# A change to a kernel

A Trainium2 kernel in raw Bass. Each change is traced through the code before it is run; then its result is given, and at the end why.

## The inputs

From the reference program:

~~~python
D_MODEL = 1024
BATCH = 1
SEQ = 1024
DEPTH = 1
DEC_BATCH = 1
DEC_SEQ = 512
PAST_LEN = 128
D_MIX = D_MODEL
HEAD_DIM = 64
CONV_W = 3 * D_MIX // 8
FOURIER_W = D_MIX // 4
SGU_W = D_MIX - CONV_W - FOURIER_W
CONV_HEADS = CONV_W // HEAD_DIM
FOURIER_GROUPS = FOURIER_W // HEAD_DIM
SGU_HEADS = SGU_W // HEAD_DIM
CONV_K = 3
CHUNK = 128
IN_W = 3 * CONV_W + FOURIER_W + 2 * SGU_W
SPLITS = (CONV_W, 2 * CONV_W, 3 * CONV_W, 3 * CONV_W + FOURIER_W, 3 * CONV_W + FOURIER_W + SGU_W)
N_EXPERTS = 16
CAPACITY_FACTOR = 2
D_EXPERT = D_MODEL
N_MOD = 6
EPS = 1e-6
kernel_name = 'hybrid_parallel_conv_fourier_sgu_ec_moe_encoder'
_drawn_inputs = setup_inputs
def setup_inputs(seed: int = 0) -> dict:
    key = jax.random.key(seed)
    ks = jax.random.split(key, 24)
    nrm = jax.random.normal
    f32 = jnp.float32
    return {
        'x_prompt': nrm(ks[0], (BATCH, SEQ, D_MODEL), f32),
        'x_sample': nrm(ks[1], (DEC_BATCH, DEC_SEQ, D_MODEL), f32),
        'c_prompt': nrm(ks[2], (BATCH, D_MODEL), f32),
        'c_sample': nrm(ks[3], (DEC_BATCH, D_MODEL), f32),
        'w_ada': nrm(ks[4], (DEPTH, D_MODEL, N_MOD * D_MODEL), f32) * (0.5 * D_MODEL ** -0.5),
        'b_ada': nrm(ks[5], (DEPTH, N_MOD * D_MODEL), f32) * 0.02,
        'g_mix': 1.0 + 0.02 * nrm(ks[6], (DEPTH, D_MODEL), f32),
        'w_in': nrm(ks[7], (DEPTH, D_MODEL, IN_W), f32) * D_MODEL ** -0.5,
        'conv_w': nrm(ks[8], (DEPTH, CONV_K, CONV_W), f32) * CONV_K ** -0.5,
        'g_sgu': 1.0 + 0.02 * nrm(ks[9], (DEPTH, SGU_W), f32),
        'w_spatial': nrm(ks[10], (DEPTH, SGU_HEADS, CHUNK, CHUNK), f32) * CHUNK ** -0.5,
        'b_spatial': 1.0 + 0.02 * nrm(ks[11], (DEPTH, SGU_HEADS, CHUNK), f32),
        'g_grp': 1.0 + 0.02 * nrm(ks[12], (DEPTH, D_MIX), f32),
        'w_out': nrm(ks[13], (DEPTH, D_MIX, D_MODEL), f32) * D_MIX ** -0.5,
        'g_ffn': 1.0 + 0.02 * nrm(ks[14], (DEPTH, D_MODEL), f32),
        'w_router': nrm(ks[15], (DEPTH, D_MODEL, N_EXPERTS), f32) * D_MODEL ** -0.5,
        'w_gate': nrm(ks[16], (DEPTH, N_EXPERTS, D_MODEL, D_EXPERT), f32) * D_MODEL ** -0.5,
        'w_up': nrm(ks[17], (DEPTH, N_EXPERTS, D_MODEL, D_EXPERT), f32) * D_MODEL ** -0.5,
        'w_down': nrm(ks[18], (DEPTH, N_EXPERTS, D_EXPERT, D_MODEL), f32) * D_EXPERT ** -0.5,
        'g_final': 1.0 + 0.02 * nrm(ks[19], (D_MODEL,), f32),
    }
def setup_inputs(seed=0):
    import zlib
    import numpy as np
    out = dict(_drawn_inputs(seed))
    spreads = {}
    factors = {'g_mix': 5.952,
     'g_sgu': 8.0,
     'b_spatial': 8.0,
     'g_grp': 8.0,
     'g_ffn': 8.0,
     'g_final': 2.829}
    for name, (base, spread) in spreads.items():
        noise = np.random.default_rng([zlib.crc32(name.encode()), seed]).standard_normal(out[name].shape)
        drawn = base * np.exp(spread * noise) if base else spread * noise
        out[name] = __import__('jax').numpy.asarray(drawn.astype(out[name].dtype))
    for name, factor in factors.items():
        out[name] = (out[name] * factor).astype(out[name].dtype)
    return out
~~~

## The kernel

This version passes the check below. Parts that the changes do not touch are left out, as marked.

~~~python
import itertools
import numpy as np
import concourse.bass as bass
from concourse import mybir
P = 128
D = 1024
KB = D // P
W = (1024, 512)
BASE = (0, W[0])
TOK = sum(W)
NT = TOK // P
GT = 4
# ... lines 13 to 16 left out
CONV_W, FOUR_W, SGU_W = 384, 256, 384
HD = 64
N_SGU = SGU_W // HD
COL = {"zb": 0, "zc": CONV_W, "za": 2 * CONV_W, "zf": 3 * CONV_W, "zu": 3 * CONV_W + FOUR_W,
# ... lines 21 to 24 left out
CAP = CAP_P + CAP_S
CAPS = (CAP_P, CAP_S)
AW = 256
N_ADA = 4
RS, SR = 3, 4
# ... lines 30 to 32 left out
SPL = 6
# ... lines 34 to 40 left out
V_C, V_GMIX, V_GGRP, V_CONV, V_GSGU, V_N = 0, 16, 24, 32, 41, 44
IDX_TILE = 2
HALF_AT = 32
NORMS = (2, 0, 1)
BLOCKS = (range(0, 3), range(3, 5), range(5, 8))
SPLIT_ORDER = [b for k in NORMS for b in BLOCKS[k]]
ROUTER = {2: (("tokens", 5), ("blocks", 6)), 3: (("logits", 6),), 4: (("tokens", 6), ("blocks", 7)), 5: (("logits", 7),),
          6: (("tokens", 7),)}
SOFTMAX_STEP, AFF_STEP = 6, 8
# ... lines 50 to 68 stand in the diff
    out = []
    for s in range(2):
        for kind, i in z_steps(s):
            if kind == "ada":
                out.append(("ada", i))
            elif kind in COL:
                out.append(("wi", s, kind, i))
                if s == 0 and (kind, i) in WO_AHEAD:
                    out.append(("wo", WO_AHEAD[kind, i]))
# ... lines 78 to 82 left out
def bank_events():
# ... lines 84 to 88 left out
    def job(*key):
        opened(*key)
        filled(*key)
# ... lines 92 to 103 left out
    for kind, i in FIRST:
# ... lines 105 to 107 left out
    for kind, i in FIRST:
        opened(kind, 0, i, 1)
    job("mod", 1)
    x_blocks(0, 0, 4, 8)
    x_blocks(0, 1, 4, 6)
    for kind, i in FIRST:
        filled(kind, 0, i, 0)
    x_blocks(0, 1, 6, 8)
    for kind, i in FIRST:
        filled(kind, 0, i, 1)
# ... lines 118 to 127 stand in the diff
                        job("ab", s, par, q)
            elif kind == "vt":
                for g in range(NG[s]):
                    job("vt", s, i, g)
            elif kind == "sv":
                for b in range(3):
                    for g in range(NG[s]):
                        job("sv", s, b, g)
            elif kind == "ssq":
                job("ssq", s, i)
# ... lines 138 to 216 left out
    home, before, user, now_open, left = {}, {}, {}, set(), {b: -1 for b in range(8)}
# ... lines 218 to 226 left out
        elif key in ADA_HALF:
# ... lines 228 to 257 left out
def encoder_kernel(nc, a, y_p, y_s):
    K = 1024
    base = (nc.sbuf_base + 63) // 64 * 64
    def at(name, offset, shape, dt=F32):
        return nc.alloc_sbuf_tensor_at(name, [P] + shape, dt, offset=base + int(offset))
    def pair(name, offsets, shape, dt=F32):
        return [at(f"{name}{s}", offsets[s] * K, shape(W[s]), dt) for s in range(2)]
    hT = pair("hT", (0, 32), lambda w: [2, KB, w], F32R)
# ... lines 266 to 272 stand in the diff
    wo = at("wo", 96 * K, [KB, 2, D], F32R)
    xg = pair("xg", (128, 0), lambda w: [w // GW, GT, D])
    ht_a = [[at(f"ht_a{s}{n}", o * K, [GW]) for n, o in enumerate(offs)] for s, offs in enumerate(((160, 162), (176, 178)))]
# ... lines 276 to 288 left out
    wraw = at("wraw", 184 * K, [RS, D])
# ... lines 290 to 326 left out
    def small(name, shape, dt=F32):
        t = at(name, top[0], shape, dt)
        n = 4
        for x in shape:
            n *= x
        top[0] += (n + 31) // 32 * 32
        return t
# ... lines 334 to 337 left out
    VT = small("VT", [V_N])
    silc = small("silc", [16])
    modT = small("modT", [2, 2, 4, 2])
    gsm = small("gsm", [2, 2, 2, 2])
    ssx = small("ssx", [NT])
    rsx = small("rsx", [NT])
    ssv = small("ssv", [NT])
    rsy = small("rsy", [NT, 3])
    ss2 = small("ss2", [NT])
    rs2 = small("rs2", [NT])
    ssf = small("ssf", [NT])
    rsf = small("rsf", [NT])
    sel = small("sel", [NE])
# ... lines 351 to 356 stand in the diff
    rowg = small("rowg", [2, NE], U32)
    halfrow = small("halfrow", [1])
    rowy = small("rowy", [1], U32)
    ssr = small("ssr", [2])
    gcur = small("gcur", [2])
    icur = small("icur", [2], U32)
    iscat = small("iscat", [2], U32)
    smax = small("smax", [TL[0], 1])
    ssh = small("ssh", [2])
    tick = small("tick", [2])
    assert base + top[0] <= nc.sbuf_usable_end, (base + top[0], nc.sbuf_usable_end)
    ps = nc.alloc_psum_tensor("ps", [P, 8, GW], F32)
# ... lines 369 to 373 left out
    def sems(*names):
        return [sem(n) for n in names]
# ... lines 376 to 379 left out
    home, before = bank_plan(events)
# ... lines 381 to 386 left out
    bank_filled = sem("bank_filled")
    drained = {"act": sem("bank_drained_by_act"), "dve": sem("bank_drained_by_dve"),
               "dve_sums": sem("bank_of_sums_drained"), "dve_mod": sem("bank_of_mod_drained")}
    def wait_filled(eng, *key):
        eng.wait_ge(bank_filled, index[key] + 1)
    def wait_drained(eng, *key):
        eng.wait_ge(drained[drainer[key]], nth[key])
    def bank(*key):
        return ps[:, home[key], :]
    def ada_bank(*key):
        return bank(*key)[:, AW * ADA_HALF[key]:AW * (ADA_HALF[key] + 1)]
# ... lines 398 to 402 left out
    raw_n = {c: n for n, c in enumerate(stream)}
    split_n = {c: n for n, c in enumerate(c for c in stream if c[0] in ("wi", "wo"))}
    ring = [c for c in stream if c[0] == "wi"]
    ring_n = {c: n for n, c in enumerate(ring)}
# ... lines 407 to 413 stand in the diff
    def wait_used(eng, c):
        wait_filled(eng, c[2], c[1], c[3], NG[c[1]] - 1)
    def split_may_go(c, ahead):
        if ahead[0] == "wo":
            return raw_n[ahead] <= raw_n[c] + 1
        early = ring_n[ahead] < ring_n[c] + SR and ahead[1] == c[1]
        return early and all(x[0] != "ada" for x in stream[raw_n[c]:raw_n[ahead] - RS + 1])
# ... lines 421 to 425 left out
            wait_filled(eng, "lg", *((s, t - 1) if t else (s - 1, TL[s - 1] - 1)))
    def wait_lgt_free(eng, s, t):
# ... lines 428 to 434 stand in the diff
    mod_out = [sem(f"mod_out{i}") for i in range(2)]
    xr_in = [sem(f"xr_in{i}") for i in range(2)]
# ... lines 437 to 439 left out
    xe_in, scattered, late_rounds = sems("xe_in", "scattered", "late_rounds")
    sp_tick, pool_tick = sems("sp_tick", "pool_tick")
    dve_step, act_step = sems("dve_step", "act_step")
    ones_set, silw_zero, silc_ready, silw_ready = sems("ones_set", "silw_zero", "silc_ready", "silw_ready")
    ssx_ready, var_x, std_x, xn_ready = sems("ssx_ready", "var_x", "std_x", "xn_ready")
    gsm_ready, ht_mod, hT_hi, hT_lo = sems("gsm_ready", "ht_mod", "hT_hi", "hT_lo")
    var_v, std_v, v_ready, conv_done = sems("var_v", "std_v", "v_ready", "conv_done")
    y_hi, y_lo, sq_done, sq_added, std_y, rsy_ready = sems("y_hi", "y_lo", "sq_done", "sq_added", "std_y", "rsy_ready")
    gsf_ready, x2_ready, ss2_ready, std_2, h2_ready, h2_first, x2_first, half_sum = sems(
        "gsf_ready", "x2_ready", "ss2_ready", "std_2", "h2_ready", "h2_first", "x2_first", "half_sum")
    sel_ready, wrt_in, exp_in, exp_out, aff_ready, topk_ready, routed = sems(
        "sel_ready", "wrt_in", "exp_in", "exp_out", "aff_ready", "topk_ready", "routed")
    w_hi, w_split = sems("w_hi", "w_split")
    t_filled, t_hi, t_lo = sems("t_filled", "t_hi", "t_lo")
    gu_filled, lo_copied, gu_summed = sems("gu_filled", "lo_copied", "gu_summed")
    silu_done, hid_done, hid_hi, hid_lo = sems("silu_done", "hid_done", "hid_hi", "hid_lo")
    d_used, ysl_copied, ye_sum, ye_ready, ye_free = sems("d_used", "ysl_copied", "ye_sum", "ye_ready", "ye_free")
    gate_cur, idx_cur, first_rows, prompt_in, prompt_hi, prompt_lo = sems(
        "gate_cur", "idx_cur", "first_rows", "prompt_in", "prompt_hi", "prompt_lo")
    ssf_ready, var_f, std_f, rsf_ready, fin_ready = sems("ssf_ready", "var_f", "std_f", "rsf_ready", "fin_ready")
    accg_in, rows_sum, ssr_ready, var_r, std_r, rows_ready, rows_out, root_set = sems(
# ... lines 461 to 486 left out
    with nc.Block() as block:
        @block.sync
        def _(sp):
# ... lines 490 to 495 left out
            def load_stream(n):
                c = stream[n]
                if n >= RS:
                    last = stream[n - RS]
# ... lines 500 to 509 stand in the diff
                if c[0] == "ada":
                    j, k = c[1] // KB, c[1] % KB
                    src = w_ada[P * k:P * (k + 1), D * (2 + j):D * (3 + j)]
                elif c[0] == "wi":
                    col = COL[c[2]] + P * c[3]
                    src = w_in[:, col:col + P].rearrange("(k p) n -> p k n", p=P)
                    slot = slot.rearrange("p (k n) -> p k n", k=KB)
                elif c[0] == "wo":
# ... lines 518 to 522 left out
                sp.dma_start(slot, src).then_inc(ws_in[n % RS], 16)
# ... lines 524 to 606 left out
        @block.gpsimd
        def _(pool):
            pool.memset(ones[:, :], 1.0).then_inc(ones_set, 1)
# ... lines 610 to 632 stand in the diff
                pool.tensor_copy(icur[:, :], rowg[:, :, bass.ds(e, 1)].rearrange("p a b -> p (a b)")
                                 ).then_inc(idx_cur, 1)
                pool.wait_ge(idx_cur, copies)
# ... lines 636 to 640 left out
            def scatter(e, copies):
# ... lines 642 to 646 left out
                pool.indirect_dma_start(acc_d, bass.IndirectOffsetOnAxis(ap=iscat[:, 0:1], axis=0), ye[:, 0, :],
                                        None, compute_op=ALU.add).then_inc(scattered, 16)
                pool.indirect_dma_start(acc_d, bass.IndirectOffsetOnAxis(ap=iscat[0:CAP_S, 1:2], axis=0),
                                        ye[0:CAP_S, 1, :], None, compute_op=ALU.add).then_inc(scattered, 16)
# ... lines 651 to 690 left out
        def _(act):
# ... lines 692 to 697 left out
            def drain(ins, *key):
                assert drainer[key] == "act"
                ins.then_inc(drained["act"], 1)
            def split_hi(c):
                n = raw_n[c]
                act.wait_ge(ws_in[n % RS], 16 * (n // RS + 1))
# ... lines 704 to 719 left out
                act.activation(dst, wraw[:, n % RS, :], ACT.Copy).then_inc(ws_hi, 1)
# ... lines 721 to 732 left out
            act.activation(silc[:, :], VT[:, V_C:V_C + 16], ACT.Silu).then_inc(silc_ready, 1)
            act.wait_ge(silc_ready, 1)
# ... lines 735 to 747 left out
            def hT_drains(s, g, pairs):
                act.wait_ge(gsm_ready, 2 if pairs.stop <= 2 else 4)
                cols = slice(GW * g, GW * (g + 1))
                for i in pairs:
# ... lines 752 to 756 left out
                    step(act.activation(tmp, bank("hT", s, g, 2 * i), ACT.Identity, bias=shift_of(s, 2 * i),
                                        scale=scale_of(s, 2 * i)))
                    after_step()
                    drain(act.activation(hT[s][:, 0, 2 * i, cols], tmp, ACT.Copy), "hT", s, g, 2 * i)
                    act.wait_ge(ht_mod, n + 1)
                    act.activation(hT[s][:, 0, 2 * i + 1, cols], ht_d[s][n % 2][:, :], ACT.Copy).then_inc(hT_hi, 1)
# ... lines 763 to 780 left out
            def mixers(s):
# ... lines 782 to 785 left out
                for g in range(NG[s]):
                    cols = slice(GW * g, GW * (g + 1))
                    for kind, i in FIRST:
                        wait_filled(act, kind, s, i, g)
                        drain(act.activation(zfT[s][:, i, cols], bank(kind, s, i, g), ACT.Copy), kind, s, i, g)
# ... lines 791 to 796 stand in the diff
                        act.activation(r, r, ACT.Sqrt).then_inc(std_v, 1)
                        if s:
                            for j in range(2, GT):
                                act.wait_ge(h2_out[j], 16 * TL[0] // GT)
                    for g in range(NG[s]):
                        cols = slice(GW * g, GW * (g + 1))
                        if kind == "zc":
# ... lines 804 to 806 left out
                            drain(act.activation(zca[s][:, cols], bank("zc", s, i, g), ACT.Copy), "zc", s, i, g)
                        if kind == "zu":
# ... lines 809 to 812 left out
                            drain(act.activation(Y[s][:, 5 + i, cols], bank("zu", s, i, g), ACT.Gelu_apprx_tanh),
                                  "zu", s, i, g)
                        if kind == "zv":
# ... lines 816 to 819 left out
                            drain(act.activation(vF[s][:, m % 2, :], bank("zv", s, i, g), ACT.Gelu_apprx_tanh),
                                  "zv", s, i, g)
                        if kind == "vt":
# ... lines 823 to 825 left out
                            drain(act.activation(v[s][:, GT * g:GT * (g + 1), P * i:P * (i + 1)],
                                                 bank("vt", s, i, g).rearrange("p (a n) -> p a n", a=GT), ACT.Copy),
                                  "vt", s, i, g)
                    if kind == "ab":
                        if s:
                            act.wait_ge(h2_ready, T0[1])
                        for par in range(2):
# ... lines 833 to 835 left out
                            drain(act.activation(out, bank("ab", s, par, 0), ACT.Copy), "ab", s, par, 0)
# ... lines 837 to 849 left out
            def y_split_hi(s, blocks):
                for b in blocks:
                    act.activation(Yhl[s][:, :, b, 0, :], Y[s][:, b, :].rearrange("p (g n) -> p g n", n=GW), ACT.Copy,
                                   scale=VT[:, V_GGRP + b:V_GGRP + b + 1]).then_inc(y_hi, 1)
            def mixers_end(s):
# ... lines 855 to 863 left out
                if s == 0:
                    for i in range(2):
                        act.wait_ge(mod_out[i], 32 * N_ADA // 2)
                for fb in range(2):
                    wait_filled(act, "even", s, fb)
                    drain(act.activation(Y[s][:, 3 + fb, half:2 * half].rearrange("p (k q) -> p q k", q=2),
# ... lines 870 to 879 left out
            def h2T_drain(s, t):
                for half in range(2):
# ... lines 882 to 885 left out
                    drain(act.activation(h2T[:, GT * half:GT * (half + 1), :].rearrange("p b n -> p (b n)"),
# ... lines 887 to 906 left out
            def residual(s):
                act.wait_ge(ones_set, 2)
                for t in range(TL[s]):
# ... lines 910 to 912 left out
                    for h in range(2) if tt < NT - 1 else ():
# ... lines 914 to 919 left out
                        drain(act.activation(x2[:, tt % 2, GW * h:GW * (h + 1)], bank("out", s, t, NORMS[0], h), ACT.Copy,
                                             scale=rsy[:, tt, NORMS[0]:NORMS[0] + 1]), "out", s, t, NORMS[0], h)
# ... lines 922 to 977 left out
            def tokens_hi(e):
                for k in range(4):
                    act.wait_ge(t_filled, e * 4 + (k + 1))
                    act.activation(xT[:, k:k + 5:4, 0:CAP],
                                   ps[:, k, 0:2 * CAP].rearrange("p (a n) -> p a n", a=2), ACT.Copy).then_inc(t_hi, 1)
            def hidden_hi(e, f):
                act.wait_ge(hid_done, e * FB + (f + 1))
                act.activation(hid[:, f, 0:CAP], hidf[:, f % 2, :], ACT.Copy).then_inc(hid_hi, 1)
# ... lines 986 to 996 left out
            def expert(e, last=False):
                for f in range(FB):
                    b = 2 * (f % 2)
                    act.wait_ge(gu_filled, e * FB + (f + 1))
                    act.activation(gu_l[:, f % 2, :, :], ps[:, b:b + 2, CAP:2 * CAP], ACT.Copy).then_inc(lo_copied, 1)
# ... lines 1002 to 1025 left out
                act.activation(ysl[0:CAP_S, :].rearrange("p (a n) -> p a n", a=2), ps[CAP_S:2 * CAP_S, 6:8, :],
                               ACT.Copy).then_inc(ysl_copied, 1)
# ... lines 1028 to 1046 left out
        def _(pe):
            order = [0]
            def open_bank(*key):
                assert events[order[0]] == ("open", key), (key, events[order[0]])
                order[0] += 1
                if before[key]:
                    wait_drained(pe, *before[key])
                return bank(*key)
            def fill(ins, *key):
                assert events[order[0]] == ("fill", key), (key, events[order[0]])
                order[0] += 1
                ins.then_inc(bank_filled, 1)
            def mm(out, lhsT, rhs, start, stop):
                return pe.matmul(out, lhsT, rhs, start=start, stop=stop, skip_group_check=True)
            def ada_mix(half):
                open_bank("adam", half)
                for k in range(KB):
                    pe.wait_ge(ada_in[KB * half + k], 16)
                    for j in range(4):
                        ins = mm(ada_bank("adam", half)[32 * j:32 * (j + 1), :], silw[:, k, :],
                                 ada_w[:, k // GT, half, k % GT, AW * j:AW * (j + 1)], k == 0, k == KB - 1)
                fill(ins, "adam", half)
            def mod_columns(half):
                open_bank("mod", half)
                wait_drained(pe, "adam", half)
                for m in range(2):
# ... lines 1073 to 1078 stand in the diff
                    open_bank("ada", n)
                at_n = raw_n["ada", c]
                pe.wait_ge(ws_in[at_n % RS], 16 * (at_n // RS + 1))
# ... lines 1082 to 1093 stand in the diff
                    out = open_bank("hT", s, g, b)
                    for t in range(GT):
                        tr = pe.transpose(out[:, P * t:P * (t + 1)], xg[s][:, g, t, P * b:P * (b + 1)], ident[:, :])
                    fill(tr, "hT", s, g, b)
# ... lines 1098 to 1101 left out
            def z_first(s, g, i):
# ... lines 1103 to 1106 left out
                for k in (2 * i, 2 * i + 1):
                    for kind, b in FIRST:
                        c = ("wi", s, kind, b)
                        if k == 0:
                            pe.wait_ge(ws_lo, split_n[c] + 1)
# ... lines 1112 to 1116 left out
            def w_in_block(s, kind, i):
                c = ("wi", s, kind, i)
                out = [open_bank(kind, s, i, g) for g in range(NG[s])]
                pe.wait_ge(ws_lo, split_n[c] + 1)
                for k in range(KB):
                    cols = slice(P * k, P * (k + 1))
                    for w, h in ((0, 0), (0, 1), (1, 0)):
                        for g in range(NG[s]):
                            last = k == KB - 1 and w == 1
                            ins = mm(out[g], slot_of(c)[:, w, cols], hT[s][:, h, k, GW * g:GW * (g + 1)],
                                     k == w == h == 0, last)
                            if last:
                                fill(ins, kind, s, i, g)
            def mixers(s):
                for i in range(KB // 2):
# ... lines 1132 to 1138 stand in the diff
                    elif kind == "vt":
                        for g in range(NG[s]):
                            wait_drained(pe, "zv", s, i, g)
                            out = open_bank("vt", s, i, g)
# ... lines 1143 to 1145 left out
                            fill(tr, "vt", s, i, g)
                    elif kind == "ab":
# ... lines 1148 to 1161 left out
            def head_dft(s):
                quarter, rows = W[s] // 4, W[s] // 8
                pe.wait_ge(folded, 8 * (s + 1))
# ... lines 1165 to 1203 left out
            def sequence_dft(s):
                quarter = W[s] // 4
                for par, name in enumerate(("even", "odd")):
# ... lines 1207 to 1210 left out
                    pe.wait_ge(ws_in[n % RS], 16 * (n // RS + 1))
# ... lines 1212 to 1223 left out
            def w_out_tile(s, t):
                tile = slice(P * (t % GT), P * (t % GT + 1))
                for k in NORMS:
# ... lines 1227 to 1229 left out
                    blocks = BLOCKS[k]
# ... lines 1231 to 1235 left out
                    for b in blocks:
                        for y, w in ((0, 0), (0, 1), (1, 0)):
                            for h in range(2):
                                last = b == blocks[-1] and y == 1
# ... lines 1240 to 1372 left out
            def product(out, slot, f):
                for k in range(KB):
# ... lines 1375 to 1378 left out
                    mm = pe.matmul(out[:, 0:2 * CAP], whi[:, slot, w], xT[:, k, :], start=k == 0, stop=k == KB - 1,
# ... lines 1380 to 1384 left out
            def down(e, k):
                for f in (2 * k, 2 * k + 1):
# ... lines 1387 to 1396 left out
                    for n in range(2):
                        w = slice(D * (f % 2) + GW * n, D * (f % 2) + GW * (n + 1))
                        pe.matmul(ps[:, 6 + n, :], both, whi[:, (8 + k) % SPL, w], start=start, stop=False)
                        mm = pe.matmul(ps[:, 6 + n, :], both, wlo[:, (8 + k) % SPL, w], start=False, stop=stop)
                mm.then_inc(d_used, 1)
# ... lines 1402 to 1429 left out
        def _(dve):
# ... lines 1431 to 1436 left out
            def drain(ins, *key):
                ins.then_inc(drained[drainer[key]], 1)
            def split_lo(c):
                dve.wait_ge(ws_hi, split_n[c] + 1)
                pair_of = wo[:, c[1], :, :] if c[0] == "wo" else slot_of(c)
                dve.tensor_tensor(pair_of[:, 1, :], wraw[:, raw_n[c] % RS, :], pair_of[:, 0, :].bitcast(F32),
                                  ALU.subtract).then_inc(ws_lo, 1)
# ... lines 1444 to 1452 left out
            step(dve.tensor_tensor(sel[:, :], ident[:, 0:NE], ident[:, 32:32 + NE], ALU.add))
            for j in (2, 3):
                after_step()
                ins = dve.tensor_tensor(sel[:, :], sel[:, :], ident[:, 32 * j:32 * j + NE], ALU.add)
                step(ins) if j < 3 else ins.then_inc(sel_ready, 1)
            wait_filled(dve, "vec")
            drain(dve.tensor_copy(VT[:, :], bank("vec")[:, 0:V_N]), "vec")
# ... lines 1460 to 1468 stand in the diff
                r = rsx[:, tt:tt + GT]
                dve.tensor_scalar(r, ssx[:, tt:tt + GT], 1.0 / D, EPS, ALU.mult, ALU.add).then_inc(var_x, 1)
# ... lines 1471 to 1473 left out
                for t in range(GT):
                    x = xg[s][:, g, t, :]
                    dve.tensor_scalar(x, x, rsx[:, tt + t:tt + t + 1], None, ALU.mult).then_inc(xn_ready, 1)
            def hT_drains(s, g, pairs):
                cols = slice(GW * g, GW * (g + 1))
                for i in pairs:
# ... lines 1480 to 1482 left out
                    dve.tensor_scalar(tmp, bank("hT", s, g, b), scale_of(s, b), shift_of(s, b),
                                      ALU.mult, ALU.add).then_inc(ht_mod, 1)
# ... lines 1485 to 1488 left out
                    drain(dve.tensor_tensor(hT[s][:, 1, b, cols], tmp, hT[s][:, 0, b, cols].bitcast(F32),
                                            ALU.subtract), "hT", s, g, b)
            def convolution(s, i):
# ... lines 1492 to 1498 left out
                dve.scalar_tensor_tensor(out=out[:, 0:w_ - 1], in0=a_[:, 1:w_], scalar=w[2], in1=out[:, 0:w_ - 1],
                                         op0=ALU.mult, op1=ALU.add).then_inc(conv_done, 1)
                dve.wait_ge(conv_done, 3 * s + i + 1)
            def v_sums(s):
# ... lines 1503 to 1510 left out
                dve.tensor_scalar(r, r, 1.0 / SGU_W, EPS, ALU.mult, ALU.add).then_inc(var_v, 1)
            def v_norm(s):
# ... lines 1513 to 1516 left out
                for t in range(TL[s]):
                    dve.tensor_scalar(v[s][:, t, :], v[s][:, t, :], r[:, t:t + 1], None, ALU.mult).then_inc(v_ready, 1)
            def fold(s):
# ... lines 1520 to 1528 left out
                for fb in range(2):
                    four = zfT[s][:, fb, :].rearrange("p (a n) -> p a n", a=4)
                    near, far = halves[s][:, fb, :, 1:quarter], halves[s][:, fb, :, half - 1:quarter:-1]
                    dve.tensor_tensor(four[:, 0:4:3, 1:quarter], near, far, ALU.add).then_inc(folded, 1)
                    dve.tensor_tensor(four[:, 1:3, 1:quarter], near, far, ALU.subtract).then_inc(folded, 1)
                ends = zfT[s][:, :, :].rearrange("p b (a n) -> p b a n", a=4)
                dve.tensor_copy(ends[:, :, 0:3:2, 0], halves[s][:, :, :, 0]).then_inc(folded, 1)
                dve.tensor_copy(ends[:, :, 3, 0], differences[:, :, quarter]).then_inc(folded, 1)
                dve.memset(ends[:, :, 1, 0], 0.0).then_inc(folded, 1)
                dve.tensor_copy(middle[:, :, 0], sums[:, :, quarter]).then_inc(folded, 1)
            def ab_drains(s):
                for par in range(2) if s == 0 else ():
                    wait_filled(dve, "ab", s, par, 1)
                    drain(dve.tensor_copy(AB[s][:, par, 1, :, :, :].rearrange("p a b c -> p (a b c)"),
                                          bank("ab", s, par, 1)), "ab", s, par, 1)
            def add_square(s, n):
# ... lines 1545 to 1548 left out
                dve.tensor_tensor(SQ[k][s][:, :], SQ[k][s][:, :], sqt[k][s][:, :], ALU.add).then_inc(sq_added, 1)
            def rs_var(s, k):
                tiles = slice(T0[s], T0[s] + TL[s])
                wait_filled(dve, "ssq", s, k)
                drain(dve.tensor_scalar(rsy[:, tiles, k], bank("ssq", s, k)[:, 0:TL[s]],
# ... lines 1554 to 1560 left out
            def mixers(s, between):
                if s:
                    for i in range(2):
                        dve.wait_ge(h2_out[i], 16 * TL[0] // GT)
                    wait_filled(dve, "h2T", 0, 5, 1)
# ... lines 1566 to 1573 stand in the diff
                        rs_var(s, 2)
                    if (kind, i) == ("zc", 2):
                        rs_inverse(s, 2)
                    for g in range(NG[s]):
                        cols = slice(GW * g, GW * (g + 1))
                        if kind == "za":
                            wait_filled(dve, "za", s, i, g)
                            wait_drained(dve, "zc", s, i, g)
                            drain(dve.tensor_tensor(zca[s][:, cols], bank("za", s, i, g), zca[s][:, cols], ALU.mult),
                                  "za", s, i, g)
                        if kind == "zb":
                            wait_filled(dve, "zb", s, i, g)
                            drain(dve.tensor_tensor(Y[s][:, i, cols], bank("zb", s, i, g), cv[s][:, cols], ALU.mult),
                                  "zb", s, i, g)
                    if (kind, i) == ("vt", 2):
                        if s:
# ... lines 1590 to 1607 left out
            def gating(s):
                dve.wait_ge(bsp_in, 16 * N_SGU)
                for i in range(3):
                    for g in range(NG[s]):
# ... lines 1612 to 1622 left out
                        drain(dve.tensor_tensor(Y[s][:, 5 + i, cols], Y[s][:, 5 + i, cols], svt[:, :], ALU.mult),
# ... lines 1624 to 1634 left out
            def mixers_end(s):
# ... lines 1636 to 1643 left out
                for fb in range(2):
# ... lines 1645 to 1650 left out
                    drain(dve.tensor_tensor(e, e, o, ALU.subtract), "odd", s, fb)
# ... lines 1652 to 1656 left out
            def h2T_drain(s, t):
# ... lines 1658 to 1661 left out
                drain(dve.tensor_copy(h2T[:, GT:KB, :].rearrange("p b n -> p (b n)"), bank("h2T", s, t, 1)),
                      "h2T", s, t, 1)
            def lt_drain(s, t):
                wait_filled(dve, "lt", s, t)
                drain(dve.tensor_copy(L[s][:, t, :], bank("lt", s, t)[:, 0:NE]), "lt", s, t)
            def last_tile():
# ... lines 1668 to 1673 left out
                for k in NORMS:
# ... lines 1675 to 1680 left out
                    for n, cols in enumerate(half):
                        wait_drained(dve, "out", s, t, k, n)
                        ins = dve.tensor_tensor(x[:, cols], x[:, cols], (xr[:, tt % 2, :] if k == NORMS[0] else h)[:, cols],
# ... lines 1684 to 1770 left out
            def aff_drains(s):
# ... lines 1772 to 1775 left out
                for g in range(NG[s]):
# ... lines 1777 to 1784 left out
                    drain(ins, "aff", s, g)
# ... lines 1786 to 1798 left out
            def topk_end(s):
# ... lines 1800 to 1813 left out
                ins = dve.tensor_tensor(i0, i0, where, ALU.add)
# ... lines 1815 to 1819 left out
            def chosen(s):
# ... lines 1821 to 1832 left out
                dve.tensor_scalar(rowid[0:cap, s, :], bank("idx", s)[0:cap, NE:2 * NE], float(BASE[s]), None, ALU.add
                                  ).then_inc(routed, 1)
                if s:
                    dve.tensor_scalar(rowg[:, 1, :], bank("idx", 1)[:, NE:2 * NE], 2.0, halfrow[:, 0:1], ALU.mult, ALU.add
# ... lines 1837 to 1840 left out
                    dve.tensor_copy(rowy[0:cap, :], bank("idx", 1)[0:cap, 2 * NE - 1:2 * NE]).then_inc(routed, 1)
                dve.wait_ge(routed, 7 if s else 3)
# ... lines 1843 to 1849 stand in the diff
                wait_filled(dve, "mod", half)
                drain(dve.tensor_copy(modT[:, half, :, :, :], ada_bank("mod", half).rearrange(
                    "p (m j n) -> p m j n", m=2, j=4)[:, :, :, 0:2]), "mod", half)
                wait_drained(dve, "mod", half)
                for s in range(2):
                    gmix = VT[:, V_GMIX + 4 * half:V_GMIX + 4 * half + 4].rearrange("p (c m) -> p m c", c=2)
                    dve.scalar_tensor_tensor(out=gsm[:, s, half, :, :], in0=modT[:, half, :, 2:4, s], scalar=1.0,
                                             in1=gmix, op0=ALU.add, op1=ALU.mult).then_inc(gsm_ready, 1)
# ... lines 1858 to 1860 left out
            for n, (h0, h1) in enumerate(((0, 4), (4, N_SGU))):
                wait_filled(dve, "wsp", n)
                drain(dve.tensor_copy(wspT[:, h0:h1, :].rearrange("p a n -> p (a n)"),
# ... lines 1864 to 1920 left out
            def outputs(e):
# ... lines 1922 to 1926 left out
                for n in range(2):
                    cols = slice(GW * n, GW * (n + 1))
                    dve.scalar_tensor_tensor(out=ye[:, 0, cols], in0=ps[:, 4 + n, :], scalar=gcur[:, 0:1],
                                             in1=gtf_b[:, 0, cols], op0=ALU.mult, op1=ALU.mult).then_inc(ye_ready, 1)
                dve.wait_ge(ysl_copied, e + 1)
                y = ye[0:CAP_S, 1, :]
                dve.tensor_tensor(y.rearrange("p (a n) -> p a n", a=2), ps[0:CAP_S, 6:8, :],
                                  ysl[0:CAP_S, :].rearrange("p (a n) -> p a n", a=2), ALU.add).then_inc(ye_sum, 1)
                dve.wait_ge(ye_sum, e + 2)
                dve.scalar_tensor_tensor(out=y, in0=y, scalar=gcur[0:CAP_S, 1:2], in1=gtf_b[0:CAP_S, 1, :],
                                         op0=ALU.mult, op1=ALU.mult).then_inc(ye_ready, 1)
# ... lines 1938 to 2036 left out
~~~

## The check

Each version is built for the chip and then run in the instruction-level simulator with its race detector on. The run must end, and the outputs must be finite and agree with the reference within bounds. A version can fail by a data race, a semaphore race, a deadlock, NaN or inf, wrong values, a read of memory that it has not written, or a refusal by the build. The simulator fills memory that was never written with NaN and refuses most reads of bytes that still belong to an earlier tile.

## Change 1, to the kernel above

~~~diff
--- before.py
+++ after.py
@@ -50,19 +50,25 @@
 ROUNDS = {9: 1, 10: 1, 11: 1, 12: 2, 14: 2, 15: 2, 16: 2, 17: 2, 19: 1, 20: 2}
 FIRST = (("zf", 0), ("zf", 1))
 AB_JOBS = (2, 1)
+N_SUMMED = (N_ADA - 1) * KB
 WO_AHEAD = {("zb", 0): 5, ("zb", 1): 6, ("zc", 2): 7, ("za", 2): 1, ("zb", 2): 2}
 def z_steps(s):
     order = ["zf0", "zf1", "zv0", "zv1", "ab0", "vt0", "zv2", "vt1", "zu0", "vt2", "zu1", "zu2", "zc0", "sv0", "za0", "zb0",
              "zc1", "za1", "ssq2", "zb1", "zc2", "za2", "zb2"]
-    out, blocks, ada = [], 0, 0
+    out, blocks, ada, due = [], 0, 0, {}
     for name in order:
         step = (name[:-1], int(name[-1]))
         out.append(step)
-        if step[0] in COL:
-            blocks += 1
-            for _ in range(2 if s == 0 and blocks >= len(FIRST) else 0):
-                out.append(("ada", ada))
-                ada += 1
+        if s or step[0] not in COL:
+            continue
+        blocks += 1
+        for _ in range(2 if blocks >= len(FIRST) else 0):
+            out.append(("ada", ada))
+            ada += 1
+            if ada % KB == 0 and ada <= N_SUMMED:
+                due[blocks + 1] = ada // KB - 1
+        if blocks in due:
+            out.append(("sum", due[blocks]))
     assert s or ada == N_ADA * KB
     return out
 def weight_stream():
@@ -118,10 +124,12 @@
     for s in range(2):
         for n, (kind, i) in enumerate(z_steps(s)):
             if kind == "ada":
-                if i % KB == 0:
+                if i == N_SUMMED:
                     opened("ada", i // KB)
-                if i % KB == KB - 1:
+                if i == N_ADA * KB - 1:
                     filled("ada", i // KB)
+            elif kind == "sum":
+                job("ada", i)
             elif kind == "ab":
                 for par in range(2):
                     for q in range(AB_JOBS[s]):
@@ -266,7 +274,9 @@
     Yhl = pair("Yhl", (0, 32), lambda w: [w // GW, KB, 2, GW], F32R)
     Y = pair("Y", (64, 64), lambda w: [KB, w])
     wring = pair("wring", (96, 0), lambda w: [SR, 2, D], F32R)
-    brow_r = at("brow_r", 76 * K, [N_ADA, AW])
+    brow_r = at("brow_r", 83 * K, [AW])
+    ada_sum = at("ada_sum", 72 * K, [2, D])
+    ada_part = at("ada_part", 68 * K, [D])
     brow_m = at("brow_m", 80 * K, [2, AW])
     stage_m = at("stage_m", 82 * K, [2, AW])
     stage_r = at("stage_r", 80 * K, [2, AW])
@@ -351,6 +361,7 @@
     chs = small("chs", [2, P])
     wspT = small("wspT", [N_SGU, P])
     middle = small("middle", [2, 32])
+    pick = small("pick", [2, 32])
     bsp = small("bsp", [3, P])
     gates = small("gates", [2, NE])
     rowid = small("rowid", [2, NE], U32)
@@ -407,7 +418,8 @@
     first_s = min(n for n, c in enumerate(ring) if c[1] == 1)
     splits = list(split_n)
     ws_in = [sem(f"ws_in{i}") for i in range(RS)]
-    ws_hi, ws_lo, ada_used, folded = sems("ws_hi", "ws_lo", "ada_used", "folded")
+    ws_hi, ws_lo, ada_used, folded, ada_dve, ada_act, ada_pool = sems(
+        "ws_hi", "ws_lo", "ada_used", "folded", "ada_dve", "ada_act", "ada_pool")
     def slot_of(c):
         n = ring_n[c]
         return wring[0][:, n % SR, :, :] if n < first_s else wring[1][:, (n - first_s + 2) % SR, :, :]
@@ -428,7 +440,7 @@
         if T0[s] + t:
             wait_filled(eng, "lt", *((s, t - 1) if t else (s - 1, TL[s - 1] - 1)))
     rows_in, small_in, wsp_in, bsp_in = sems("rows_in", "small_in", "wsp_in", "bsp_in")
-    brow_in, brow_zero = sems("brow_in", "brow_zero")
+    brow_in, brow_zero, brow_row, pick_ready = sems("brow_in", "brow_zero", "brow_row", "pick_ready")
     ada_in = [sem(f"ada_in{i}") for i in range(2 * KB)]
     x_in = [sem(f"x_in{i}") for i in range(3)]
     gtm_in, ffn_in, gtf_in = sems("gtm_in", "ffn_in", "gtf_in")
@@ -500,10 +512,13 @@
                     if last[0] == "dft":
                         wait_filled(sp, ("even", "odd")[last[2]], last[1], 1)
                     elif last[0] == "ada":
-                        if last[1] % KB == KB - 1:
+                        if last[1] < N_SUMMED:
+                            sp.wait_ge(ada_dve, last[1] + 1)
+                            sp.wait_ge(ada_act, last[1] + 1)
+                        elif last[1] % KB == KB - 1:
                             wait_filled(sp, "ada", last[1] // KB)
                         else:
-                            sp.wait_ge(ada_used, last[1] + 1 - last[1] // KB)
+                            sp.wait_ge(ada_used, last[1] + 1 - N_SUMMED)
                     else:
                         sp.wait_ge(ws_lo, split_n[last] + 1)
                 slot = wraw[:, n % RS, :]
@@ -610,23 +625,50 @@
             pool.memset(eps[:, :], EPS).then_inc(ones_set, 1)
             pool.memset(silw[:, :, :], 0.0).then_inc(silw_zero, 1)
             pool.memset(brow_m[:, :, :], 0.0).then_inc(brow_zero, 1)
-            pool.memset(brow_r[:, :, :], 0.0).then_inc(brow_zero, 1)
-            pool.wait_ge(brow_zero, 2)
+            pool.memset(pick[:, :, :], 0.0).then_inc(pick_ready, 1)
+            pool.wait_ge(pick_ready, 1)
+            for s in range(2):
+                pool.memset(pick[:, s, s:s + 1], 1.0).then_inc(pick_ready, 1)
+            pool.wait_ge(brow_zero, 1)
             for s in range(2):
                 for q in range(2):
                     pool.dma_start(brow_m[2 * 32 * q + s:2 * 32 * q + 64:32, :, :],
                                    a["b_ada"][0, D * q:D * (q + 1)].rearrange("(h c n) -> c h n", h=2, c=2)
                                    ).then_inc(brow_in, 16)
-                pool.dma_start(brow_r[s:P:32, :, :], a["b_ada"][0, 2 * D:6 * D].rearrange("(m j n) -> j m n", j=4, n=AW)
-                               ).then_inc(brow_in, 16)
             for h in range(N_SGU):
                 pool.dma_start(bsp[HD * (h % 2):HD * (h % 2) + HD, h // 2, :],
                                a["b_spatial"][0, h:h + 1, :].to_broadcast([HD, P])).then_inc(bsp_in, 16)
-            for j in range(N_ADA):
+            def bias_row(j):
+                for s in range(2):
+                    pool.dma_start(brow_r[s:P:32, :], a["b_ada"][0, D * (2 + j):D * (3 + j)].rearrange("(j n) -> j n", j=4)
+                                   ).then_inc(brow_row, 16)
+            def mod_rows(j):
                 wait_drained(pool, "ada", j)
                 for s in range(2):
                     pool.dma_start(mod_d[s, D * (2 + j):D * (3 + j)].rearrange("(j n) -> j n", j=4),
                                    stage_r[s:P:32, j % 2, :]).then_inc(mod_out[j % 2], 16)
+            wait_drained(pool, "mod", 1)
+            pool.memset(brow_r[:, :], 0.0).then_inc(brow_zero, 1)
+            pool.wait_ge(brow_zero, 2)
+            bias_row(0)
+            for c in range(N_SUMMED):
+                j, k = c // KB, c % KB
+                if j and k == 0:
+                    wait_filled(pool, "ada", j - 1)
+                pool.wait_ge(ada_act, c + 1)
+                if k == 0:
+                    ins = pool.tensor_copy(ada_sum[:, 1, :], ada_part[:, :])
+                else:
+                    pool.wait_ge(ada_pool, c)
+                    ins = pool.tensor_tensor(ada_sum[:, 1, :], ada_sum[:, 1, :], ada_part[:, :], ALU.add)
+                ins.then_inc(ada_pool, 1)
+                if j and k == 0:
+                    mod_rows(j - 1)
+                    bias_row(j)
+            for j in (N_ADA - 2, N_ADA - 1):
+                mod_rows(j)
+                if j < N_ADA - 1:
+                    bias_row(j + 1)
             wait_filled(pool, "ada", N_ADA - 1)
             pool.dma_start(silw[:, :, 0:NE], a["w_router"][0].rearrange("(k p) n -> p k n", p=P)).then_inc(wrt_in, 16)
             def gather(e, copies):
@@ -791,6 +833,13 @@
                 for n, (kind, i) in enumerate(z_steps(s)):
                     if kind in COL:
                         split_ahead(("wi", s, kind, i))
+                    if kind == "ada" and i < N_SUMMED:
+                        at_n = raw_n["ada", i]
+                        act.wait_ge(ws_in[at_n % RS], 16 * (at_n // RS + 1))
+                        if i:
+                            act.wait_ge(ada_pool, i)
+                        act.activation(ada_part[:, :], wraw[:, at_n % RS, :], ACT.Copy,
+                                       scale=silc[:, KB + i % KB:KB + i % KB + 1]).then_inc(ada_act, 1)
                     if (kind, i) == ("zc", 0):
                         act.wait_ge(var_v, s + 1)
                         r = ssv[:, T0[s]:T0[s] + TL[s]]
@@ -1073,6 +1122,16 @@
                     tr = pe.transpose(ada_bank("mod", half)[:, P * m:P * (m + 1)], stage_m[:, half, P * m:P * (m + 1)],
                                       ident[:, :])
                 fill(tr, "mod", half)
+            def ada_sums(n):
+                open_bank("ada", n)
+                pe.wait_ge(ada_dve, KB * (n + 1))
+                pe.wait_ge(ada_pool, KB * (n + 1))
+                pe.wait_ge(pick_ready, 3)
+                for s in range(2):
+                    for j in range(4):
+                        ins = mm(ada_bank("ada", n)[32 * j:32 * (j + 1), :], pick[:, s, :],
+                                 ada_sum[:, s, AW * j:AW * (j + 1)], s == 0, s == 1)
+                fill(ins, "ada", n)
             def ada(c):
                 n, k = c // KB, c % KB
                 if k == 0:
@@ -1082,12 +1141,10 @@
                 for j in range(4):
                     ins = mm(ada_bank("ada", n)[32 * j:32 * (j + 1), :], silw[:, k, :],
                              wraw[:, at_n % RS, AW * j:AW * (j + 1)], k == 0, k == KB - 1)
-                    if j < 3:
-                        continue
-                    if k < KB - 1:
-                        ins.then_inc(ada_used, 1)
-                    else:
-                        fill(ins, "ada", n)
+                if k < KB - 1:
+                    ins.then_inc(ada_used, 1)
+                else:
+                    fill(ins, "ada", n)
             def x_blocks(s, g, first, end):
                 pe.wait_ge(xn_ready, T0[s] + GT * (g + 1))
                 for b in range(first, end):
@@ -1132,7 +1189,10 @@
                     wait_pair(s, NG[s] - 1, i)
                 for n, (kind, i) in enumerate(z_steps(s)):
                     if kind == "ada":
-                        ada(i)
+                        if i >= N_SUMMED:
+                            ada(i)
+                    elif kind == "sum":
+                        ada_sums(i)
                     elif kind in COL:
                         if (kind, i) not in FIRST:
                             w_in_block(s, kind, i)
@@ -1460,9 +1520,23 @@
             def ada_drain(n):
                 cols = stage_r[:, n % 2, :]
                 wait_filled(dve, "ada", n)
+                dve.wait_ge(brow_row, 32 * (n + 1))
                 if n >= 2:
                     dve.wait_ge(mod_out[n % 2], 32)
-                drain(dve.tensor_tensor(cols, ada_bank("ada", n), brow_r[:, n, :], ALU.add), "ada", n)
+                drain(dve.tensor_tensor(cols, ada_bank("ada", n), brow_r[:, :], ALU.add), "ada", n)
+            def ada_prompt(c):
+                j, k = c // KB, c % KB
+                acc, chunk = ada_sum[:, 0, :], wraw[:, raw_n["ada", c] % RS, :]
+                dve.wait_ge(ws_in[raw_n["ada", c] % RS], 16 * (raw_n["ada", c] // RS + 1))
+                if k == 0:
+                    if j:
+                        wait_filled(dve, "ada", j - 1)
+                    ins = dve.tensor_scalar(acc, chunk, silc[:, k:k + 1], None, ALU.mult)
+                else:
+                    dve.wait_ge(ada_dve, c)
+                    ins = dve.scalar_tensor_tensor(out=acc, in0=chunk, scalar=silc[:, k:k + 1], in1=acc, op0=ALU.mult,
+                                                   op1=ALU.add)
+                ins.then_inc(ada_dve, 1)
             def x_norm(s, g):
                 tt = T0[s] + GT * g
                 dve.wait_ge(ssx_ready, tt + GT)
@@ -1566,8 +1640,14 @@
                 for n, (kind, i) in enumerate(z_steps(s)):
                     if kind in COL:
                         split_ahead(("wi", s, kind, i))
-                    if kind == "ada" and i % KB == KB - 1:
-                        ada_drain(i // KB)
+                    if kind == "ada" and i == 0:
+                        dve.wait_ge(silc_ready, 1)
+                    if kind == "ada" and i < N_SUMMED:
+                        ada_prompt(i)
+                    if kind == "sum":
+                        ada_drain(i)
+                    if kind == "ada" and i == N_ADA * KB - 1:
+                        ada_drain(N_ADA - 1)
                     if (kind, i) == ("zc", 0):
                         v_norm(s)
                     if (kind, i) == ("zb", 1):
@@ -1843,7 +1923,7 @@
                 drain(dve.memset(tick[:, 0:1], 0.0), "idx", s)
                 wait_drained(dve, "idx", s)
             def mod_drain(half):
-                dve.wait_ge(brow_in, 16 * 6)
+                dve.wait_ge(brow_in, 16 * 4)
                 wait_filled(dve, "adam", half)
                 drain(dve.tensor_tensor(stage_m[:, half, :], ada_bank("adam", half), brow_m[:, half, :], ALU.add),
                       "adam", half)
~~~

### Trace

1. The hunks, in the diff's order.
- `z_steps`: adds `N_SUMMED` = 24, the `due` dictionary and ("sum", n) steps for s = 0.
- `bank_events`: ada banks 0..2 become a `job` at the sum step; bank 3 opens at 24 and fills at 31.
- Memory: `brow_r` to 83K as [AW]; new `ada_sum` at 72K [2, D], `ada_part` at 68K [D] and small `pick` [2, 32].
- Semaphores: `ada_dve`, `ada_act`, `ada_pool`, `brow_row`, `pick_ready`.
- SP: slot reuse waits on `ada_dve` and `ada_act`, or `ada_used` rebased by 24.
- Pool: pick memsets, bias rows, the running sum of `ada_part`, `mod_rows`.
- ACT: writes `ada_part` = chunk times a silc column.
- PE: `ada_sums`; `ada` only from 24 on.
- DVE: `ada_prompt`, a changed `ada_drain`, `brow_in` 96 to 64.

2. Step order, run by hand. COL blocks count zf0 1, zf1 2, zv0 3, zv1 4, zv2 5, zu0 6, zu1 7, zu2 8, zc0 9, za0 10, zb0 11, zc1 12, za1 13, zb1 14, zc2 15, za2 16, zb2 17. Two ada steps follow each block from 2 on: 16 × 2 = 32, so the assert holds. ada reaches 8 at block 5, 16 at block 9 and 24 at block 13, so `due` = {6: 0, 10: 1, 14: 2}. The tail reads za1, ada22, ada23, ssq2, zb1, ada24, ada25, sum2. The last sum therefore stands after zb1.

3. Do the event list and PE agree? At a sum step the events have open then fill; PE's `ada_sums` does `open_bank` and then one `fill`. For n = 3, PE opens at k = 0 (i = 24) and fills at k = 7 (i = 31), matching `i == N_SUMMED` and `i == N_ADA * KB - 1`. The asserts are satisfied.

4. Can round 1 deadlock? DVE `ada_prompt(8)` waits for bank ("ada", 0), filled by sum0 on PE after zu0. PE needs `ada_dve` 8 and `ada_pool` 8, both produced by chunks 0..7. ACT at c = 8 needs `ada_pool` 8; at c = 9 it needs 9, which Pool gives after `wait_filled(pool, "ada", 0)`. Pool increments before entering `mod_rows(0)`, whose wait is on DVE's drain at sum0. That drain needs `brow_row` 32 from `bias_row(0)`, issued before the loop. No cycle appears. The last round ends the same way: `mod_rows(2)`, `bias_row(3)`, then `ada_drain(3)` at 128.

5. SP slot release: chunk c < 24 needs both readers, `ada_dve` c+1 and `ada_act` c+1. For c = 24 the wait is `ada_used` ≥ 1, and for 30 it is 7; PE gives one per k < 7. The counts fit.

6. Bias bytes: `brow_r` at 83K..84K shares bytes with `stage_m[:, 1]` (82K + 1K). Pool waits for ("mod", 1) drained before the memset, and the mod transposes that read it complete before that drain. `bias_row(j+1)` follows `mod_rows(j)`, which waits for the drain that read `brow_r`. `stage_r` rows 2 and 3 are guarded by `mod_out` 32. `brow_in` now counts 4 DMAs, 64. This place closes.

7. Operand legality and values. Pool touches only SBUF. `pick[:, s, :]` selects column s, so the matmul sums over partitions and row s of each 32-row group receives the sum for s; it starts with s = 0 and stops with s = 1. The four j groups lie in four quadrants, and the Trainium skill's PSUM page gives the zero region per bank and quadrant, so their starts do not clear one another. silc column k serves the prompt and KB + k the sample. Arithmetic stands.

8. Who else owns 68K..84K? `Y[0]` starts at 64K with 4 KiB per block: block 1 is 68K..72K, block 2 is 72K..76K, block 3 is 76K..80K. `ada_part` is therefore exactly Y block 1, and `ada_sum` is blocks 2 and 3. DVE writes Y block i at the zb steps: `Y[s][:, i, cols]`. zb2 comes after sum2 and `ada_drain(2)`, and blocks 3 and 4 come in `mixers_end`, so `ada_sum` is safe. zb1 writes block 1 before sum2. Any earlier occupants of 68K..76K would sit in left-out lines.

9. Is the ACT write of `ada_part` for c = 23 ordered before zb1's drain? wo 6 stands right behind zb1 in the stream (`WO_AHEAD["zb", 1]`), and `split_may_go` admits a wo at raw_n + 1. If it is split at DVE's zb1 step, its `ws_hi` comes from ACT at or after zb1's step, later in ACT's FIFO than chunk 23. On that reading the ACT write is covered.

10. Is Pool's read of that chunk ordered? Pool does `pool.wait_ge(ada_act, 24)`, reads `ada_part` in the `tensor_tensor`, and raises `ada_pool` to 24. DVE at zb1 waits for ssq 2 (through `rs_var`), for zb filled, and for splits. `ada_pool` is a new name, so every wait on it is in the diff: ACT waits for at most 23 (c = 23), Pool itself, and PE in `ada_sums(2)` for 24. On PE that last wait follows `w_in_block` of zb1, so the zb1 fill does not carry it. ACT's chunk 23 wait proves only that Pool finished with chunk 22.

11. Could another Pool signal carry it? After c = 23 Pool goes to `mod_rows(2)`, which waits for the drain of ("ada", 2), itself behind sum2 and so behind zb1 on DVE. No other Pool increment falls between. The slot reuse waits in SP do not use `ada_pool`. The left-out lines are unchanged and cannot name the new semaphore. Hence Pool's read of 68K..72K for c = 23 and DVE's write of `Y[0][:, 1, cols]` have no path between them. Engines are independent processors as the Trainium skill's overview states, so only a semaphore would order them.

12. Does zb0 raise the same problem? It writes 64K..68K, outside `ada_part`. Chunk 22's read is covered through ACT's wait for 23 and the later split noted in step 9. The hole is the last chunk alone.

13. Weighing. Banks, slot counts, bias rows and values hold on the printed lines. The unordered pair is structural on every schedule, whatever the simulated timing: Pool's chunk-23 read of `ada_part` against DVE's zb1 product on the same bytes. If the write won, the third modulation row would also be wrong, but the detector should meet the missing order first. The forecast is a data race.

Verdict before the run: it fails with a data race (chance of passing: 8 in 100).

### Result

The version failed with a data race.

~~~text
RaceCondition: Single-core race (core 0)
WRITE(Y0_53) without proper synchronization with prior op READ(ada_part_59) which is Pool instruction #57, but this WRITE is only synchronized with Pool instructions through #56.
Prior Instruction I-737 :  PL TensorTensor wait:S[ada_pool]>=23 out=[dt.float32@ada_sum_58_set+1024:[[2048, 128], [1, 1024]]] in=[dt.float32@ada_sum_58_set+1024:[[2048, 128], [1, 1024]], dt.float32@ada_part_59_set:[[1024, 128], [1, 1024]]] op=AluOpType.add  update:S[ada_pool]++1
Current Instruction I-6042 : DVE TensorTensor wait:S[bank_filled]>=69 out=[dt.float32@Y0_53_set+1024:[[8192, 128], [1, 512]]] in=[dt.float32@ps_set+2048:[[4096, 128], [1, 512]], dt.float32@cv0_78_set:[[1024, 128], [1, 512]]] op=AluOpType.mult  update:S[bank_drained_by_dve]++1
Prior Instruction Traceback:
  File
~~~

## Trying a fix

Steps 10 and 11 found this. Prior I-737, waiting for `ada_pool` 23, is Pool #57's chunk-23 read of `ada_part`; current I-6042 writes `Y0` at +1024, block 1, group 0. The covered #56 leaves that read out. DVE needs `ada_pool` 24 before zb1's product.

~~~diff
--- before.py
+++ after.py
@@ -1663,4 +1663,6 @@
                                   "za", s, i, g)
                         if kind == "zb":
+                            if (s, i) == (0, 1):
+                                dve.wait_ge(ada_pool, N_SUMMED)
                             wait_filled(dve, "zb", s, i, g)
                             drain(dve.tensor_tensor(Y[s][:, i, cols], bank("zb", s, i, g), cv[s][:, cols], ALU.mult),
~~~

Count 24 is raised by the chunk-23 add itself, so both groups of zb1 follow its read. Pool needs only `ada_act` 24 and its own 23 for it; ACT stands before zb1, and round 2's bank wait ends at sum1, so no cycle appears. `ada_sum` is read before sum2's fill, ahead of zb2. `brow_r` is released by drain 3. The remaining risk is a later fault in left-out lines that this race hid. Chance of passing: 87 in 100.

The patched version deadlocked.

~~~text
DeadlockException: Deadlock detected!
simulate(): machine quiescent with 5 timeline(s) still parked — deadlock:
  Core 0: DVE waits for PE, PE waits for DVE.
  The program has branches, so an instruction said to be still to come may never run.
  Core 0: DVE is stuck at I-6049 (EventSemaphore, just before kernel.py:1526): bank_filled (Sem100) is 70 and must be >= 71. PE I-2960 (Matmult, kernel.py:1109) would add 1, but comes 9 instructions after I-2951, where PE is stuck; 178 more instructions would add to it.
  Core 0: PE is stuck at I-2951 (EventSemaphore, just before kernel.py:1109): bank_of_mod_drained (Sem104) is 6 and must be >= 8. DVE I-6050 (TensorTensor, kernel.py:1526) would add 1, but comes 1 instruction after I-6049, where DVE is stuck; 1 more instruction would add to it.
[cut]
~~~

### A second try, on top of the first

The first fault is gone: DVE has passed zb1's products. A second fault, hidden by the race, shows. DVE I-6049 needs `bank_filled` 71, the fill of ("ada", 2); PE I-2951 comes before that fill and needs `bank_of_mod_drained` 8. Four adam/mod drains and two ada drains make 6; banks 2 and 3 bring 7 and 8. In `z_steps`, block 14 appends ada24 and ada25 before sum2, so ("ada", 3) is opened first. The left-out plan then likely makes it the predecessor of ("ada", 2) in a shared bank: count 8 comes from a bank filled only at ada31, after sum2. Step 3 checked that the orders agree, not this inversion. One repair is to close bank 2 before bank 3 opens. Appending each due sum before its block's ada steps does so on every engine; the others move harmlessly.

~~~diff
--- before.py
+++ after.py
@@ -63,4 +63,6 @@
             continue
         blocks += 1
+        if blocks in due:
+            out.append(("sum", due[blocks]))
         for _ in range(2 if blocks >= len(FIRST) else 0):
             out.append(("ada", ada))
@@ -68,6 +70,4 @@
             if ada % KB == 0 and ada <= N_SUMMED:
                 due[blocks + 1] = ada // KB - 1
-        if blocks in due:
-            out.append(("sum", due[blocks]))
     assert s or ada == N_ADA * KB
     return out
~~~

The tail becomes zb1, sum2, ada24, so ("ada", 2) is filled and drained before ("ada", 3) opens, and no sum's start falls inside bank 3's group. The weight stream keeps its order. Sum0 needs only chunks 0 to 7; DVE now drains it before `ada_prompt(8)`, and Pool's round 1 starts after the same fill. Bias counts 32, 64 and 96 precede their drains. Left-out bank planning and a later hidden fault remain the risks. Chance of passing: 85 in 100.

The patched version passed the check.

The run confirms both hunks together; the move was never tested without the wait, and nothing was run on a chip. The wait supplies the missing order and the move removes the wait cycle: a cure. DVE gives up its freedom from Pool at zb1, and each sum loses two ada steps of slack. That banks 2 and 3 follow each other in the plan, and that bank 2 is "drained before" bank 3 opens, was guessed at left-out lines.

## Why change 1 failed

The rule comes from the code and the first message: the write that overwrites a buffer must be ordered after the last read of it on every other engine, by a wait or a chain of waits that covers that read. Before the change PE summed chunk 23 straight from `wraw`, and nothing of the sums lay on `Y[0]` block 1.

The second rule comes from `wait_drained(pe, *before[key])` in `open_bank`: a bank job must not wait for the drain of a job whose fill comes later in PE's own order. Before the change each of the four ada jobs opened at `i % KB == 0`, after the previous one had filled at `i % KB == KB - 1`. The change let job 3 open at chunk 24 while job 2 came two steps later as one open and fill. The plan itself is left out, so their shared bank is likely, not shown.

The Trainium skill's overview calls the engines independent processors and unsynchronized access to one memory a real hazard. On a chip a late Pool read could therefore take conv products into the sample's third modulation sum; not run.

The trace in hindsight. The forecast was right for the first fault, and by the true cause: steps 8, 10 and 11 decided it. The trace missed a second fault, a deadlock that the race hid. Step 2 had written down that ada24 and ada25 stand before sum2, and step 3 compared PE with the event list, but neither asked what opening bank 3 before bank 2's job does to the waits in `open_bank`. Step 4's look for a cycle covered the chunk and bias counts, and not that order, so its "The last round ends the same way" was false: with the race repaired, the machine stood still in `ada_sums(2)`. Step 13's claim that the banks hold was false for the same reason. Step 8 left the earlier owners of 68K to 76K open, and step 9 leaned on unprinted split code; the check of the patched version met no fault in either.

To carry over. When a new scratch buffer is laid over a block of a later tensor, find the last reader of the scratch on each engine, and check that the first overwrite is ordered, directly or through other waits, after that reader's final count and not only the count before it. When a change delays a bank job, check also whether a later job that may share its bank now opens before it and fills after it: agreement between the event list and the engine does not rule out a wait on a drain still to come.
